# A change to a kernel

A Trainium2 kernel in raw Bass. Each change is traced through the code before it is run; then its result is given, and at the end why.

## The inputs

From the reference program:

~~~python
D_MODEL = 2048
BATCH = 1
SEQ = 256
DEPTH = 2
HEAD_DIM = 128
GRID_W = 64
BLOCK = 128
EPS = 1e-6
A_HEADS = 8
NA_ROWS = 8
NA_COLS = 16
B_Q_HEADS = 8
B_KV_HEADS = 2
AXIAL_THETA = 10000.0
C_Q_HEADS = 12
C_KV_HEADS = 4
C_WINDOW = 128
C_SIDE_BLOCKS = -(-C_WINDOW // BLOCK)
D_DILATIONS = ((128, 1), (512, 4), (2048, 16))
D_GROUPS = len(D_DILATIONS)
D_SLOTS = 4
D_Q_HEADS = D_GROUPS * D_SLOTS
ROPE_THETA = 500000.0
ROPE_DIMS = HEAD_DIM // 4
FFN_HIDDEN = ((-(-8 * D_MODEL // 3)) + 255) // 256 * 256
N_EVEN = (DEPTH + 1) // 2
N_ODD = DEPTH // 2
AB_IN = (3 * A_HEADS + B_Q_HEADS + 2 * B_KV_HEADS) * HEAD_DIM
AB_OUT = (A_HEADS + B_Q_HEADS) * HEAD_DIM
CD_IN = (C_Q_HEADS + 2 * C_KV_HEADS + D_Q_HEADS + 2 * D_SLOTS) * HEAD_DIM
CD_OUT = (C_Q_HEADS + D_SLOTS) * HEAD_DIM
kernel_name = "hybrid_natten_axial_window_dilated_encoder"
_drawn_inputs = setup_inputs
def setup_inputs(seed: int = 0) -> dict:
    key = jax.random.key(seed)
    ks = jax.random.split(key, 20)
    nrm = lambda k, shape, sc: jax.random.normal(k, shape, jnp.float32) * sc
    gain = lambda k, shape: 1.0 + 0.05 * jax.random.normal(k, shape, jnp.float32)
    return {
        "x": nrm(ks[0], (BATCH, SEQ, D_MODEL), 1.0),
        "attn_norm": gain(ks[1], (DEPTH, D_MODEL)),
        "ffn_norm": gain(ks[2], (DEPTH, D_MODEL)),
        "ab_w_in": nrm(ks[3], (N_EVEN, D_MODEL, AB_IN), D_MODEL ** -0.5),
        "ab_w_out": nrm(ks[4], (N_EVEN, AB_OUT, D_MODEL), AB_OUT ** -0.5),
        "a_q_norm": gain(ks[5], (N_EVEN, HEAD_DIM)),
        "a_k_norm": gain(ks[6], (N_EVEN, HEAD_DIM)),
        "a_rpb": nrm(ks[7], (N_EVEN, A_HEADS, 2 * NA_ROWS - 1, 2 * NA_COLS - 1), 0.5),
        "b_q_norm": gain(ks[8], (N_EVEN, HEAD_DIM)),
        "b_k_norm": gain(ks[9], (N_EVEN, HEAD_DIM)),
        "cd_w_in": nrm(ks[10], (N_ODD, D_MODEL, CD_IN), D_MODEL ** -0.5),
        "cd_w_out": nrm(ks[11], (N_ODD, CD_OUT, D_MODEL), CD_OUT ** -0.5),
        "c_q_norm": gain(ks[12], (N_ODD, HEAD_DIM)),
        "c_k_norm": gain(ks[13], (N_ODD, HEAD_DIM)),
        "c_sink": nrm(ks[14], (N_ODD, C_Q_HEADS), 0.5),
        "d_q_norm": gain(ks[15], (N_ODD, HEAD_DIM)),
        "d_k_norm": gain(ks[16], (N_ODD, HEAD_DIM)),
        "w_gate": nrm(ks[17], (DEPTH, D_MODEL, FFN_HIDDEN), D_MODEL ** -0.5),
        "w_up": nrm(ks[18], (DEPTH, D_MODEL, FFN_HIDDEN), D_MODEL ** -0.5),
        "w_down": nrm(ks[19], (DEPTH, FFN_HIDDEN, D_MODEL), FFN_HIDDEN ** -0.5),
    }
def setup_inputs(seed=0):
    import zlib
    import numpy as np
    out = dict(_drawn_inputs(seed))
    spreads = {}
    factors = {'attn_norm': 2.739,
     'a_q_norm': 5.45,
     'a_k_norm': 6.192,
     'b_q_norm': 8.0,
     'b_k_norm': 8.0,
     'c_q_norm': 8.0,
     'c_k_norm': 8.0,
     'c_sink': 8.0,
     'd_q_norm': 8.0,
     'd_k_norm': 8.0}
    for name, (base, spread) in spreads.items():
        noise = np.random.default_rng([zlib.crc32(name.encode()), seed]).standard_normal(out[name].shape)
        drawn = base * np.exp(spread * noise) if base else spread * noise
        out[name] = __import__('jax').numpy.asarray(drawn.astype(out[name].dtype))
    for name, factor in factors.items():
        out[name] = (out[name] * factor).astype(out[name].dtype)
    return out
~~~

## The kernel

This version passes the check below. Parts that the changes do not touch are left out, as marked.

~~~python
from contextlib import ExitStack
import concourse.bass as bass
from concourse import mybir
F32 = mybir.dt.float32
F32R = mybir.dt.float32r
BF16 = mybir.dt.bfloat16
ALU = mybir.AluOpType
ACT = mybir.ActivationFunctionType
AX = mybir.AxisListType
P = 128
SEQ = 256
TOK = SEQ // P
D_MODEL = 2048
FFN = 5632
DH = 128
N = 512
KC = D_MODEL // P
HC = FFN // P
XT = D_MODEL // N
HT = FFN // N
EPS = 1e-6
SCALE = DH ** -0.5
RING = 4
LEAD = RING - 1
UC = 2
KU = KC // UC
DOWN_UNITS = [(k, 2) for k in range(0, 20, 2)] + [(k, 1) for k in range(20, 24)] + [(k, 2) for k in range(24, HC, 2)]
DU = len(DOWN_UNITS)
assert DU % RING == 0 and KU % RING == 0 and sum(n for _, n in DOWN_UNITS) == HC
AB_TILES = [(8, "kv_b", 0), (6, "q_b", 0), (7, "q_b", 4), (0, "q_a", 0), (2, "k_a", 0), (4, "v_a", 0),
            (1, "q_a", 4), (3, "k_a", 4), (5, "v_a", 4)]
CD_TILES = [(8, "k_d", 0), (5, "q_d", 0), (6, "q_d", 4), (7, "q_d", 8), (3, "k_c", 0), (4, "v_c", 0),
            (0, "q_c", 0), (1, "q_c", 4), (2, "q_c", 8), (9, "v_d", 0)]
AB_ITEMS = ([("b", h, 25 + 2 * h, 30 + 2 * h, 32 + 2 * h) for h in range(8)]
            + [("a", h, t, t + 4, t + 6) for h, t in enumerate((48, 50, 52, 54, 72, 73, 74, 75))])
CD_ITEMS = ([("d", s, 41 + 4 * s, 46 + 4 * s, 82 + s) for s in range(4)]
            + [("c", h, t, t + 4, t + (6 if h < 4 else 5)) for h, t in enumerate(
                (65, 67, 69, 71, 73, 74, 75, 76, 81, 82, 83, 84))])
AB_CHUNKS = list(range(8, 16)) + list(range(8))
CD_CHUNKS = list(range(8)) + list(range(12, 16)) + list(range(8, 12))
CHUNK_OF = {"a": 0, "b": 8, "c": 0, "d": 12}
MASK_OF = {"c": 0, "d": 1}
OUT_UNITS = [(n, k) for half in range(2) for n in range(2) for k in range(4 * half, 4 * half + 4)]
OUT_UNITS += [(n, k) for n in range(2, XT) for k in range(KU)]
OUT_END = [max(i for i, (tile, _) in enumerate(OUT_UNITS) if tile == n) for n in range(XT)]
PAIR_UNITS = 2 * KU
# ... lines 47 to 62 left out
        self.finished = finished_before
        self.finish_rank = {}
# ... lines 65 to 82 left out
    def exp_tick(self, n):
        kind, _, at, *_ = self.items[n]
        return at + (3 if kind == "d" else 2)
    def qk_tick(self, p, after):
        return KU * (p + 1) + after
    def tile_of(self, kind, head):
        for p, (_, k, h0) in enumerate(self.tiles):
            if k == kind and h0 <= head < h0 + 4:
                return p
        raise KeyError((kind, head))
def plan():
    ph, u, a, b, f, th = {}, 0, 0, 0, 0, 2 * XT
    mixers = []
    heads = qk = finished = 0
    last_users = {}
    for layer, (tiles, items, chunks) in enumerate(((AB_TILES, AB_ITEMS, AB_CHUNKS), (CD_TILES, CD_ITEMS, CD_CHUNKS))):
# ... lines 99 to 102 left out
        heads, qk, finished = heads + len(items), qk + len(m.qk_tiles), finished + len(m.finish_rank)
# ... lines 104 to 114 left out
    def __init__(self, eng, sem):
        self.eng, self.sem, self.n = eng, sem, 0
    def then(self, ins):
        self.n += 1
        ins.then_inc(self.sem, 1)
        self.eng.wait_ge(self.sem, self.n)
def encoder(nc, x, attn_gain, ffn_gain, ab_w_in, ab_w_out, a_gain, a_bias, b_gain, cd_w_in, cd_w_out,
            cd_gain, cd_gain_rot, sink, w_gate, w_up, w_down, ident, ident16, masks, axial, partial, out):
    ph, mixers, n_units = plan()
    with ExitStack() as ctx:
        def sb(name, shape, dt=F32, c=ctx):
            return c.enter_context(nc.sbuf_tensor(name, shape, dt))
        def sem(name):
            return ctx.enter_context(nc.semaphore(name))
        psum = ctx.enter_context(nc.psum_tensor("psum", [P, 8, N], F32))
        ACC = [psum[:, 0:2, :], psum[:, 2:4, :]]
        SCORES = 2
        TBANK = 5
        OBANK = 7
        sb("front_pad", [P, 480])
        x_res = sb("x_res", [P, TOK, D_MODEL])
        xt_hi = sb("xt_hi", [P, KC, SEQ], F32R)
# ... lines 137 to 142 left out
        turn_sb = sb("turn_sb", [P, 4, SEQ])
        land_sb = sb("land_sb", [P, 4, TOK, 4, 32])
# ... lines 145 to 211 left out
        t_read = [sem("t0_read"), sem("t1_read")]
        turned = sem("turned")
        tile_split = sem("tile_split")
        x_stored = sem("x_stored")
# ... lines 216 to 225 left out
        gain_ready = sem("gain_ready")
        qk_ready = sem("qk_ready")
        l_full = sem("l_full")
        biased = sem("biased")
# ... lines 230 to 238 left out
        def t_bank(f):
            return psum[:, TBANK + f % 2, :].rearrange("p (c t) -> p c t", c=2)
        def wait_read(eng, *fills):
            for f in fills:
                eng.wait_ge(t_read[f % 2], f // 2 + 1)
        def o_bank():
            return psum[:, OBANK, 0:SEQ]
        def heads_of(s, n):
            return s[:, :, 0:n * DH].rearrange("p t (h d) -> p t h d", d=DH)
        def keys_tensor(kind):
            return {"kv_b": kt_b, "k_a": kt_a, "k_c": kt_c, "k_d": kt_d}[kind]
        def query_tile(kind, h0):
            return {"q_b": qt_b, "q_a": qt_a, "q_c": qt_c, "q_d": qt_d}[kind][:, h0 // 4]
        def query(kind, h, tok):
            return {"a": qt_a, "b": qt_b, "c": qt_c, "d": qt_d}[kind][:, h // 4, tok, h % 4, :]
        def keys(kind, h):
            kt = {"a": kt_a, "b": kt_b, "c": kt_c, "d": kt_d}[kind]
            return kt[:, h // 4, :, :, h % 4, :].rearrange("p a t i -> p t a i")
        def pt_of(layer, n):
            if layer == 0:
                return ab_pt[:, n % 2]
            return d_pt[:, n] if n < 4 else cd_pt[:, n % 2]
        def residual_use(layer, name, n):
            p = ph[name, layer]
            if name == "down":
                return 0, n + p["a"]
            return (1, p["b"]) if n == 1 else (0, p["a"] + max(n - 1, 0))
        def residual_units(layer, name, n):
            p = ph[name, layer]
            return p["u"] + (OUT_END[n] + 1 if name == "out" else (n + 1) * DU)
        def wait_residual(eng, layer, name, n):
            pair, use = residual_use(layer, name, n)
            eng.wait_ge(acc_free[pair], use * 2 + 2)
        def turn_count(layer, name, n):
            return n + (ph[name, layer]["th"] - 2 * XT) // 2 + 1
        def split_count(layer, name, half):
            return ph[name, layer]["th"] - 2 * XT + half + 1
        RES = {("out", 0): 0, ("down", 0): XT, ("out", 1): 2 * XT, ("down", 1): 3 * XT}
        LN_OF = {("out", 0): 1, ("down", 0): 2, ("out", 1): 3}
        GAIN_OF = [0, 2, 1, 3]
        w_in = [ab_w_in, cd_w_in]
        w_out = [ab_w_out, cd_w_out]
        CONST, CONST2 = 16, 16 * 8
        block_dram = nc.dram_tensor("block_dram", (P, 4, TOK * 4 * 32), F32, kind="Internal").ap()
        block = ctx.enter_context(nc.Block())
        @block.sync
        def _(sp):
            def load(u, slot, src, c0, n, cols, first=False):
                if not first:
                    sp.wait_ge(lo_ready, u - RING + 1)
                rows = src[c0 * P:(c0 + n) * P, cols].rearrange("(c p) n -> p c n", p=P)
                sp.dma_start(w_raw[:, slot, 0:n, :], rows).then_inc(w_loaded[slot], 16)
            def load_input(j):
                xv = x.rearrange("(t p) n -> p t n", p=P)
                sp.dma_start(x_res[:, :, j * N:(j + 1) * N], xv[:, :, j * N:(j + 1) * N]).then_inc(x_loaded[j], 16)
            def move_qk(layer, v):
                m = mixers[layer]
                for q, p in enumerate(m.qk_tiles):
                    _, kind, h0 = m.tiles[p]
                    run = TOK * 32 * (2 if kind == "kv_b" else 4)
                    at = m.qk_tick(p, 2) + RING + LEAD + 1
                    if v == at:
                        sp.wait_ge(qk_blocks, m.qk0 + q + 1)
                        sp.dma_start(block_dram[:, :, 0:run], turn_sb[:, :, 0:run]).then_inc(blocks_out, 16)
                    if v == at + 1:
                        sp.wait_ge(blocks_out, 16 * (m.qk0 + q + 1))
                        if kind[0] == "q" and m.finish_rank[p]:
                            sp.wait_ge(qk_ready, m.finish_rank[p])
                        dst = land_sb[:] if kind[0] == "q" else keys_tensor(kind)[:, h0 // 4]
                        dst = dst.rearrange("p a t c i -> p a (t c i)")
                        for b in range(4):
                            src = block_dram[:, b, 0:run].rearrange("(a j) x -> j a x", a=4)
                            sp.dma_start(dst[32 * b:32 * b + 32], src).then_inc(qk_landed, 16)
            constants = [(axial_sb[:], axial, const2_loaded), (b_gain_sb[:], b_gain, const2_loaded),
                         (gain_a[:], a_gain, const2_loaded), (sink_sb[:], sink, const2_loaded),
# ... lines 314 to 318 left out
            for layer in range(2):
                m = mixers[layer]
                for p, (col, _, _) in enumerate(m.tiles):
                    for k in range(KU):
# ... lines 323 to 326 left out
                        load(u, k % RING, w_in[layer], UC * k, UC, slice(col * N, col * N + N), first=u < RING)
                        if RING <= u < RING + len(constants) // 2:
                            for dst, src, loaded in constants[2 * (u - RING):2 * (u - RING) + 2]:
                                sp.dma_start(dst, src).then_inc(loaded, 16)
                for i, (n, k) in enumerate(OUT_UNITS):
                    move_qk(layer, KU * len(m.tiles) + i)
                    load(ph["out", layer]["u"] + i, i % RING, w_out[layer], m.chunks[UC * k], UC,
                         slice(n * N, n * N + N))
# ... lines 335 to 343 left out
        def _(pe):
            def unit(u, slot, hi, lo, chunks, pair, use, first, last):
                pe.wait_ge(lo_ready, u + 1)
                for tok in range(TOK):
# ... lines 348 to 350 left out
                    for c, chunk in enumerate(chunks):
                        acc = ACC[pair][:, tok, :]
                        nc.tensor.matmul(acc, hi[:, chunk, ts], w_hi[:, slot, c, :], start=first and c == 0, stop=False)
                        nc.tensor.matmul(acc, hi[:, chunk, ts], w_lo[:, slot, c, :], start=False, stop=False)
                        end = last and c == len(chunks) - 1
                        mm = nc.tensor.matmul(acc, lo[:, chunk, ts], w_hi[:, slot, c, :], start=False, stop=end)
                    if last and tok == 0:
                        mm.then_inc(acc_done[pair], 1)
                mm.then_inc(unit_used, 1)
            def use_positive(use, tok):
                return not isinstance(use, int) or use > 0
            def wait_t_free(f):
                if f >= 2:
                    wait_read(pe, f - 2)
            def transposes(src, bank):
                for c in range(2):
                    for tok in range(TOK):
                        mm = nc.tensor.transpose(t_bank(bank)[:, c, tok * P:tok * P + P], src(c, tok), ident_sb[:])
                mm.then_inc(t_full, 1)
            def attention(layer, t):
                m = mixers[layer]
                for n, (kind, h, _, at, _) in enumerate(m.items):
                    if t == at:
                        f = m.fill["p", n]
                        pe.wait_ge(probs_ready, m.head0 + n + 1)
                        pe.wait_ge(t_read[0], XT + f)
                        slot = 0 if kind == "d" else n % 3
                        transposes(lambda kt, qt: probs[:, slot, qt, kt * P:kt * P + P], 0)
                for n in m.pv:
                    kind, h, _, _, at = m.items[n]
                    if t == at:
                        r = m.pv_rank[n]
                        pe.wait_ge(t_read[0], XT + m.fill["p", n] + 1)
                        vt = {"a": v_a, "b": v_b, "c": v_c, "d": v_d}[kind]
                        vh = {"a": h, "b": h // 4, "c": h // 3, "d": h}[kind]
                        vp = {"a": m.tile_of("v_a", h) if kind == "a" else 0, "b": 0,
                              "c": m.v_tiles[0], "d": m.v_tiles[-1]}[kind]
                        pe.wait_ge(acc_free[0], TOK * (ph["in", layer]["a"] + vp + 1))
                        if m.head0 + r:
                            pe.wait_ge(ot_ready, m.head0 + r)
                        for kt in range(TOK):
                            mm = nc.tensor.matmul(o_bank(), vt[:, kt, vh * DH:vh * DH + DH],
                                                  pt_of(layer, n)[:, kt, :], start=kt == 0, stop=kt == TOK - 1)
                        mm.then_inc(o_full, 1)
                for n, (kind, h, at, *_) in enumerate(m.items):
                    if t == at:
                        need = {"a": ("k_a", h), "b": ("q_b", h), "c": ("q_c", h), "d": ("q_d", 8 + h)}[kind]
                        p = m.tile_of(*need)
                        pe.wait_ge(qk_ready, m.finish_rank[p] + 1)
                        if kind in "cd" and n in (0, 4):
                            pe.wait_ge(const2_loaded, CONST2)
                        for what, count in m.bank_waits[n].items():
                            pe.wait_ge({"biased": biased, "exp_done": exp_done}[what], count)
                        for g, b in enumerate(m.banks[n]):
                            qh = 4 * g + h
                            kh = {"a": h, "b": h // 4, "c": h // 3, "d": h}[kind]
                            for tok in range(TOK):
                                dst = psum[:, SCORES + b, tok * SEQ:tok * SEQ + SEQ]
                                if kind in "cd":
                                    nc.tensor.matmul(dst, ident16_sb[:], mask_sb[:, MASK_OF[kind] + g, tok, :],
                                                     start=True, stop=False)
                                mm = nc.tensor.matmul(dst, query(kind, qh, tok), keys(kind, kh),
                                                      start=kind in "ab", stop=True)
                        mm.then_inc(l_full, 1)
            def input_transposes(j):
                pe.wait_ge(x_loaded[j], 16)
                for half in range(2):
                    wait_t_free(2 * j + half)
                    transposes(lambda c, tok: x_res[:, tok, (4 * j + 2 * half + c) * P:(4 * j + 2 * half + c + 1) * P],
                               half)
            pe.wait_ge(ident_loaded, 16)
            input_transposes(0)
            for layer in range(2):
                m, pi, po, pu, pd = mixers[layer], *(ph[s, layer] for s in ("in", "out", "up", "down"))
                for p in range(len(m.tiles)):
                    for k in range(KU):
                        t = KU * p + k
                        if layer == 0 and p == 0 and k % 2 == 0 and k // 2 + 1 < XT:
                            input_transposes(k // 2 + 1)
                        if p == 0:
                            if layer == 0:
                                wait_read(pe, k)
                            else:
                                pe.wait_ge(tile_split, split_count(0, "down", k))
                        unit(pi["u"] + t, k % RING, xt_hi, xt_lo, (2 * k, 2 * k + 1), 0, pi["a"] + p, k == 0, k == KU - 1)
                        attention(layer, t)
                for i, (n, k) in enumerate(OUT_UNITS):
# ... lines 438 to 443 left out
                    if i < PAIR_UNITS:
                        attention(layer, KU * len(m.tiles) + i)
                def up_tile(i, first):
                    for half in range(2):
                        for k in range(KU):
                            if first and half == 0:
                                pe.wait_ge(tile_split, split_count(layer, "out", k))
                            unit(i * (2 * KU) + (pu["u"] + half * KU + k), k % RING, xt_hi, xt_lo, (2 * k, 2 * k + 1),
                                 half, i + (pu["a"] if half == 0 else pu["b"]), k == 0, k == KU - 1)
                up_tile(0, True)
                with pe.Fori(0, HT - 1) as j:
                    up_tile(j + 1, False)
                def down_tile(n, first):
                    for k, (c0, nch) in enumerate(DOWN_UNITS):
                        if first:
                            pe.wait_ge(tile_split, split_count(layer, "up", (c0 + nch - 1) // 2))
                        unit(n * DU + (pd["u"] + k), k % RING, ht_hi, ht_lo, range(c0, c0 + nch), 0, n + pd["a"],
                             k == 0, k == DU - 1)
# ... lines 462 to 465 left out
        def _(act):
            def split(u, slot, n=UC, ring_full=True):
                act.wait_ge(w_loaded[slot], loads(u, slot))
                if ring_full:
                    act.wait_ge(unit_used, u - RING + 1)
                nc.scalar.activation(w_hi[:, slot, 0:n, :], w_raw[:, slot, 0:n, :], ACT.Copy).then_inc(hi_ready, 1)
            def loads(u, slot):
                if isinstance(u, int):
                    return 16 * (u // RING + 1)
                return u * (16 // RING) + 16 - (16 // RING) * slot
            def tok_done(pair, tok, uses, units):
                if tok == 0:
                    act.wait_ge(acc_done[pair], uses)
                else:
                    act.wait_ge(unit_used, units)
            def fill_to_xt(f_count, bank, chunk, gain, gain_col):
                act.wait_ge(t_full, f_count)
                for c in range(2):
                    ins = nc.scalar.activation(chunk_of(xt_hi, chunk, c), t_bank(bank)[:, c, :], ACT.Copy,
                                               scale=gain_of(gain, gain_col, c))
                ins.then_inc(t_hi, 1)
            def chunk_of(t, chunk, c):
                return t[:, bass.ds(chunk + c, 1), :].rearrange("p c t -> p (c t)")
            def gain_of(gain, col, c):
                return gain_x[:, gain, bass.ds(col + c, 1)]
            def residual_ssq(layer, name, n):
                wait_residual(act, layer, name, n)
                act.wait_ge(ssq_done, n + XT * LN_OF[name, layer])
                for tok in range(TOK):
                    ins = nc.scalar.activation(stage[2][:, tok, :], stage[0][:, tok, :], ACT.Square,
                                               accum_out=ssq[:, tok, bass.ds(n, 1)])
                ins.then_inc(ssq_done, 1)
            def residual_hi(layer, name, n):
                gain = GAIN_OF[LN_OF[name, layer]]
                act.wait_ge(turned, turn_count(layer, name, n))
                for half in range(2):
                    for c in range(2):
                        ins = nc.scalar.activation(chunk_of(xt_hi, n * 4 + 2 * half, c), turn_sb[:, 2 * half + c, :],
                                                   ACT.Copy, scale=gain_of(gain, n * 4 + 2 * half, c))
                    ins.then_inc(t_hi, 1)
            def store(n):
                dst = out.rearrange("(t p) n -> p t n", p=P)
                for tok in range(TOK):
                    act.wait_ge(acc_free[0], n * 2 + (2 * ph["down", 1]["a"] + tok + 1))
                    act.dma_start(dst[:, tok, bass.ds(n * N, N)], stage[0][:, tok, :]).then_inc(stored, 16)
            def silu(layer, i):
                pu = ph["up", layer]
                for tok in range(TOK):
                    tok_done(0, tok, i + (pu["a"] + 1), i * (2 * KU) + (pu["u"] + KU))
                    ins = nc.scalar.activation(stage[0][:, tok, :], ACC[0][:, tok, :], ACT.Silu,
                                               scale=rstd[:, 2 * layer + 1, tok:tok + 1])
                    ins.then_inc(acc_free[0], 1)
            def hidden_hi(layer, i):
                act.wait_ge(turned, turn_count(layer, "up", i))
                for half in range(2):
                    nc.scalar.activation(ht_hi[:, bass.ds(i * 4 + 2 * half, 2), :], turn_sb[:, 2 * half:2 * half + 2, :],
                                         ACT.Copy).then_inc(t_hi, 1)
            def evacuate(layer, p):
                m, pi = mixers[layer], ph["in", layer]
                _, kind, h0 = m.tiles[p]
                if p == 0:
                    act.wait_ge(rstd_ready, 2 * layer + 1)
# ... lines 528 to 530 left out
                for tok in range(TOK):
# ... lines 532 to 534 left out
                    if kind == "kv_b":
                        nc.scalar.activation(v_b[:, tok, :], acc[:, 2 * DH:], ACT.Copy, scale=scale)
                        nc.scalar.activation(stage[0][:, tok, 0:2 * DH], acc[:, 0:2 * DH], ACT.Copy,
                                             scale=scale).then_inc(acc_free[0], 1)
                    elif kind[0] == "v":
                        dst = {"v_a": v_a, "v_c": v_c, "v_d": v_d}[kind][:, tok, h0 * DH:h0 * DH + N]
                        nc.scalar.activation(dst, acc, ACT.Copy, scale=scale).then_inc(acc_free[0], 1)
                    else:
                        nc.scalar.activation(stage[0][:, tok, :], acc, ACT.Copy, scale=scale).then_inc(acc_free[0], 1)
            def attention(layer, t):
                m = mixers[layer]
                for n in m.pv:
                    kind, h, _, _, at = m.items[n]
                    if t == at + 1:
                        r = m.pv_rank[n]
                        act.wait_ge(o_full, m.head0 + r + 1)
                        nc.scalar.activation(ht_hi[:, CHUNK_OF[kind] + h, :], o_bank(),
                                             ACT.Copy).then_inc(ot_hi_ready, 1)
                for q, p in enumerate(m.qk_tiles):
                    _, kind, h0 = m.tiles[p]
                    cols = 2 * DH if kind == "kv_b" else N
                    if t == m.qk_tick(p, 0):
                        act.wait_ge(acc_free[0], 2 * (ph["in", layer]["a"] + p + 1))
                        nc.scalar.activation(stage[1][:, :, 0:cols], stage[0][:, :, 0:cols],
                                             ACT.Square).then_inc(sq_ready, 1)
                    if t == m.qk_tick(p, 8 if kind[-1] != "a" else 7) and p in m.finish_rank:
                        act.wait_ge(qk_landed, 64 * (m.qk0 + q + 1))
                        if kind != "k_a":
                            dst = query_tile(kind, h0).rearrange("p t c (a i) -> p (t c) a i", a=4)
                            src = land_sb[:].rearrange("p a t c i -> p (t c) a i")
                            nc.scalar.activation(dst, src, ACT.Copy).then_inc(qk_ready, 1)
                            continue
                        tile = kt_a[:, h0 // 4].rearrange("p a t c i -> p (a t c i)")
                        if h0 == 0:
                            act.wait_ge(const2_loaded, CONST2)
                            nc.scalar.activation(gain_qk[:], gain_a[:, 0:1], ACT.Copy,
                                                 scale=gain_a[:, 1:2]).then_inc(gain_ready, 1)
                            act.wait_ge(gain_ready, 1)
                        nc.scalar.activation(tile, tile, ACT.Copy, scale=gain_qk[:]).then_inc(qk_ready, 1)
                for n, (kind, h, _, at, _) in enumerate(m.items):
                    if t == at + 1:
                        f = m.fill["p", n]
                        act.wait_ge(t_full, 2 * XT + f + 1)
                        if kind != "d" and n >= (2 if layer == 0 else 6):
                            act.wait_ge(o_full, m.head0 + m.pv_rank[n - 2] + 1)
                        nc.scalar.activation(pt_of(layer, n), t_bank(0), ACT.Copy).then_inc(t_read[0], 1)
                for n, (kind, h, at, *_) in enumerate(m.items):
                    if t == m.exp_tick(n):
                        act.wait_ge(negmax_ready, m.head0 + n + 1)
                        banks = m.banks[n]
                        s = n % 4
                        for tok in range(TOK):
                            bias, den = negmax[:, s, tok:tok + 1], denom[:, s, tok:tok + 1]
                            if kind == "d":
                                src = psum[:, SCORES:SCORES + 3, tok * SEQ:tok * SEQ + SEQ]
                                ins = nc.scalar.activation(probs[:, :, tok, :], src, ACT.Exp, bias=bias, scale=SCALE,
                                                           accum_out=den)
                            elif kind == "a":
                                ins = nc.scalar.activation(probs[:, n % 3, tok, :], logit_sb[:, n % 2, tok, :], ACT.Exp,
                                                           bias=bias, accum_out=den)
                            else:
                                src = psum[:, SCORES + banks[0], tok * SEQ:tok * SEQ + SEQ]
                                ins = nc.scalar.activation(probs[:, n % 3, tok, :], src, ACT.Exp, bias=bias, scale=SCALE,
                                                           accum_out=den)
                        if kind == "c":
                            ins = nc.scalar.activation(sinkexp[:, s, :], negmax[:, s, :], ACT.Exp, bias=sink_sb[:, h:h + 1])
                        ins.then_inc(exp_done, 1)
                        if kind == "a" and h + 2 < 8:
                            act.dma_start(bias_sb[:, h % 2], a_bias[h + 2]).then_inc(bias_loaded[h % 2], 16)
# ... lines 604 to 606 left out
            def input_hi(j):
                for half in range(2):
                    fill_to_xt(2 * j + half + 1, half, 4 * j + 2 * half, 0, 4 * j + 2 * half)
            def input_ssq(j):
                act.wait_ge(x_loaded[j], 16)
                if j:
                    act.wait_ge(ssq_done, j)
                for tok in range(TOK):
                    ins = nc.scalar.activation(stage[2][:, tok, :], x_res[:, tok, j * N:(j + 1) * N], ACT.Square,
                                               accum_out=ssq[:, tok, j:j + 1])
                ins.then_inc(ssq_done, 1)
            for layer in range(2):
                m, pi, po, pu, pd = mixers[layer], *(ph[s, layer] for s in ("in", "out", "up", "down"))
                for p in range(len(m.tiles)):
                    for k in range(KU):
                        u = pi["u"] + KU * p + k
                        if k == LEAD and p:
                            evacuate(layer, p - 1)
                        if layer == 0 and p == 0 and k % 2 == 0:
                            input_hi(k // 2)
                        split(u, k % RING, ring_full=u >= RING)
                        if layer == 0 and p == 0 and k % 2 == 1:
                            input_ssq(k // 2)
                        attention(layer, KU * p + k - LEAD)
                        if layer == 1 and p == 0 and k == LEAD + 3:
                            residual_hi(0, "down", XT - 1)
                        if layer == 1 and p == 0 and k == LEAD + 2:
                            residual_ssq(0, "down", XT - 1)
                            act.wait_ge(unit_used, pi["u"])
                            act.dma_start(partial_sb[:], partial).then_inc(cd_const_loaded, 16)
                            act.dma_start(cd_gain_sb[:], cd_gain).then_inc(cd_const_loaded, 16)
                for i in range(len(OUT_UNITS)):
                    if i == LEAD:
                        evacuate(layer, len(m.tiles) - 1)
                    split(po["u"] + i, i % RING)
                    if i < PAIR_UNITS:
                        attention(layer, KU * len(m.tiles) + i - LEAD)
                    for n in range(XT - 1):
                        if i == OUT_END[n] + (5 if n == 0 else 7):
                            residual_hi(layer, "out", n)
                        if i == OUT_END[n] + 6:
                            residual_ssq(layer, "out", n)
                def up_tile(i, first):
                    for half in range(2):
                        for k in range(KU):
                            if half == 1 and k == LEAD:
                                if first:
                                    act.wait_ge(rstd_ready, 2 * layer + 2)
                                    act.wait_ge(x_stored, RES["down", layer] + 1)
                                silu(layer, i)
                            split(i * (2 * KU) + (pu["u"] + half * KU + k), k % RING)
                            if first and half == 0 and k == LEAD + 2:
                                residual_ssq(layer, "out", XT - 1)
                            if first and half == 0 and k == LEAD + 3:
                                residual_hi(layer, "out", XT - 1)
                            if not first and half == 0 and k == LEAD + 3:
                                hidden_hi(layer, i - 1)
                up_tile(0, True)
                with act.Fori(0, HT - 1) as j:
                    up_tile(j + 1, False)
                def down_tile(n, first):
                    for k, (_, nch) in enumerate(DOWN_UNITS):
                        split(n * DU + (pd["u"] + k), k % RING, nch)
                        if first:
                            if k == LEAD + 3:
                                hidden_hi(layer, HT - 1)
                        elif layer == 0:
                            if k == LEAD + 2:
                                residual_ssq(layer, "down", n - 1)
                            if k == LEAD + 3:
                                residual_hi(layer, "down", n - 1)
                        elif k == LEAD + 1:
                            store(n - 1)
                down_tile(0, True)
# ... lines 681 to 685 left out
        def _(dve):
            step = Steps(dve, dve_step)
            def split(u, slot, n=UC):
                dve.wait_ge(hi_ready, u + 1)
                nc.vector.tensor_tensor(w_lo[:, slot, 0:n, :], w_raw[:, slot, 0:n, :],
                                        w_hi[:, slot, 0:n, :].bitcast(F32), ALU.subtract).then_inc(lo_ready, 1)
            def tok_done(pair, tok, uses, units):
                if tok == 0:
                    dve.wait_ge(acc_done[pair], uses)
                else:
                    dve.wait_ge(unit_used, units)
            def fill_to_xt(hi_count, bank, chunk, gain, gain_col):
                dve.wait_ge(t_hi, hi_count)
                for c in range(2):
                    hi = xt_hi[:, bass.ds(chunk + c, 1), :].rearrange("p c t -> p (c t)")
                    lo = xt_lo[:, bass.ds(chunk + c, 1), :].rearrange("p c t -> p (c t)")
                    ins = nc.vector.scalar_tensor_tensor(out=lo, in0=t_bank(bank)[:, c, :],
                                                         scalar=gain_x[:, gain, bass.ds(gain_col + c, 1)],
                                                         in1=hi.bitcast(F32), op0=ALU.mult, op1=ALU.subtract)
                ins.then_inc(t_read[bank], 1)
            def residual_add(layer, name, n):
                if (name, layer) == ("down", 1):
                    dve.wait_ge(x_stored, RES[name, layer] + 1)
                    dve.wait_ge(stored, n * (16 * TOK) + 16 * TOK)
                else:
                    dve.wait_ge(x_stored, n + (RES[name, layer] + 1))
                    dve.wait_ge(ssq_done, n + XT * LN_OF[name, layer])
                pair, use = residual_use(layer, name, n)
                for tok in range(TOK):
                    tok_done(pair, tok, use + 1, residual_units(layer, name, n))
                    ins = nc.vector.tensor_tensor(stage[0][:, tok, :], ACC[pair][:, tok, :],
                                                  x_res[:, tok, bass.ds(n * N, N)], ALU.add)
                    ins.then_inc(acc_free[pair], 1)
            def turn(layer, name, n, q):
                if q == 0:
                    dve.wait_ge(t_hi, n * 2 + ph[name, layer]["th"])
                    if name == "up":
                        dve.wait_ge(acc_free[1], n * 2 + (2 * ph[name, layer]["b"] + 2))
                    else:
                        wait_residual(dve, layer, name, n)
                    if name == "out":
                        dve.wait_ge(qk_landed, 64 * (mixers[layer].qk0 + len(mixers[layer].qk_tiles)))
                src = stage[1 if name == "up" else 0][:].rearrange("p t (c r j) -> p r c t j", c=4, r=4)
                dst = turn_sb[:].rearrange("p c (t q i) -> p q c t i", t=TOK, q=4)
                for r in range(4):
                    ins = nc.vector.transpose(dst[32 * r:32 * r + 32, q], src[32 * q:32 * q + 32, r])
                if q == 3:
                    ins.then_inc(turned, 1)
            def residual_lo(layer, name, n):
                gain = GAIN_OF[LN_OF[name, layer]]
                dve.wait_ge(turned, turn_count(layer, name, n))
                for half in range(2):
                    dve.wait_ge(t_hi, n * 2 + (ph[name, layer]["th"] + half + 1))
                    for c in range(2):
                        hi = xt_hi[:, bass.ds(n * 4 + 2 * half + c, 1), :].rearrange("p c t -> p (c t)")
                        lo = xt_lo[:, bass.ds(n * 4 + 2 * half + c, 1), :].rearrange("p c t -> p (c t)")
                        ins = nc.vector.scalar_tensor_tensor(out=lo, in0=turn_sb[:, 2 * half + c, :],
                                                             scalar=gain_x[:, gain, bass.ds(n * 4 + 2 * half + c, 1)],
                                                             in1=hi.bitcast(F32), op0=ALU.mult, op1=ALU.subtract)
                    ins.then_inc(tile_split, 1)
            def mean_square(ln):
                dve.wait_ge(ssq_done, XT * (ln + 1))
                nc.vector.tensor_reduce(msq[:], ssq[:], AX.X, ALU.add).then_inc(msq_ready, 1)
            def hidden(layer, i):
                pu = ph["up", layer]
                dve.wait_ge(acc_free[0], i * 2 + (2 * pu["a"] + 2))
                for tok in range(TOK):
                    tok_done(1, tok, i + (pu["b"] + 1), (i + 1) * (2 * KU) + pu["u"])
                    ins = nc.vector.scalar_tensor_tensor(out=stage[1][:, tok, :], in0=ACC[1][:, tok, :],
                                                         scalar=rstd[:, 2 * layer + 1, tok:tok + 1],
                                                         in1=stage[0][:, tok, :], op0=ALU.mult, op1=ALU.mult)
                    ins.then_inc(acc_free[1], 1)
            def hidden_lo(layer, i):
                dve.wait_ge(turned, turn_count(layer, "up", i))
                for half in range(2):
                    dve.wait_ge(t_hi, i * 2 + (ph["up", layer]["th"] + half + 1))
                    cs = bass.ds(i * 4 + 2 * half, 2)
                    ins = nc.vector.tensor_tensor(ht_lo[:, cs, :], turn_sb[:, 2 * half:2 * half + 2, :],
                                                  ht_hi[:, cs, :].bitcast(F32), ALU.subtract)
                    ins.then_inc(tile_split, 1)
            def rotate_axial(which):
# ... lines 767 to 770 left out
                for tok in range(TOK):
                    for s in range(2):
                        pair = "p h (a s j) -> p h a s j"
                        dst = n0[:, tok].rearrange(pair, a=2, s=2)[:, :, :, s, :]
                        src = n2[:, tok].rearrange(pair, a=2, s=2)[:, :, :, 1 - s, :]
                        sin = axial_sb[:, 2 * which + 1, tok].rearrange("p (a s j) -> p a s j", a=2, s=2)[:, :, s, :]
                        ins = nc.vector.tensor_tensor(dst, src, sin.unsqueeze(1).broadcast_to([P, nh, 2, DH // 4]),
                                                      ALU.mult)
                step.then(ins)
# ... lines 780 to 793 left out
            def blocks(layer, q, kind):
                m = mixers[layer]
                dve.wait_ge(qk_normed, m.qk0 + q + 1)
                if m.qk0 + q:
                    dve.wait_ge(qk_landed, 64 * (m.qk0 + q))
                if kind == "kv_b":
                    for tok in range(TOK):
                        dst = turn_sb[:, :, 64 * tok:64 * tok + 64].rearrange("p b (c i) -> p c b i", c=2)
                        ins = nc.vector.transpose(dst, stage[0][:, tok, 0:2 * DH].rearrange("p (c b j) -> p c b j", c=2, b=4))
                else:
                    src = stage[2 if kind in ("q_a", "k_a") else 0]
                    dst = turn_sb[:].rearrange("p b (g i) -> p g b i", g=TOK * 4)
                    ins = nc.vector.transpose(dst, src[:].rearrange("p t (c b j) -> p (t c) b j", c=4, b=4))
                ins.then_inc(qk_blocks, 1)
            def attention(layer, t):
                m = mixers[layer]
                for n in m.pv:
                    kind, h, _, _, at = m.items[n]
# ... lines 812 to 887 left out
            def input_lo(j):
                for half in range(2):
                    fill_to_xt(2 * j + half + 1, half, 4 * j + 2 * half, 0, 4 * j + 2 * half)
            for layer in range(2):
                m, pi, po, pu, pd = mixers[layer], *(ph[s, layer] for s in ("in", "out", "up", "down"))
                for p in range(len(m.tiles)):
                    for k in range(KU):
                        if layer == 1 and p == 0 and k == LEAD - 1:
# ... lines 896 to 902 left out
                        if layer == 1 and p == 0 and LEAD - 1 <= k < LEAD + 3:
                            turn(0, "down", XT - 1, k - LEAD + 1)
                        if layer == 0 and p == 1 and k == 0:
                            dve.wait_ge(const2_loaded, CONST2)
                            step.then(nc.vector.tensor_scalar(neg_sink[:], sink_sb[:], -1.0, None, ALU.mult))
                            g = b_gain_sb[:].unsqueeze(2).broadcast_to([P, 4, TOK, DH])
                            step.then(nc.vector.tensor_tensor(axial_sb[:], axial_sb[:], g, ALU.mult))
                        if layer == 1 and p == 0 and k == LEAD + 3:
                            residual_lo(0, "down", XT - 1)
                            mean_square(2)
                        if layer == 1 and p == 0 and k == LEAD + 4:
                            dve.wait_ge(cd_const_loaded, 32)
                            g = cd_rot_sb[:].rearrange("p w k d -> p (w k) d").unsqueeze(2).broadcast_to([P, 8, TOK, 32])
                            tab = partial_sb[:].rearrange("p w k t d -> p (w k) t d")
                            step.then(nc.vector.tensor_tensor(tab, tab, g, ALU.mult))
                for i in range(len(OUT_UNITS)):
                    for n in range(XT - 1):
                        if i == OUT_END[n] + LEAD:
                            residual_add(layer, "out", n)
                    split(po["u"] + i, i % RING)
                    if i < PAIR_UNITS:
                        attention(layer, KU * len(m.tiles) + i - LEAD)
                    for n in range(XT - 1):
                        late = i - OUT_END[n] - LEAD
                        if n == 0 and 0 <= late < 2:
                            turn(layer, "out", n, 2 * late)
                            turn(layer, "out", n, 2 * late + 1)
                        elif n and 0 <= late < 4:
                            turn(layer, "out", n, late)
                        if late == (3 if n == 0 else 5):
                            residual_lo(layer, "out", n)
                def up_tile(i, first):
                    for half in range(2):
                        for k in range(KU):
                            if half == 0 and k == LEAD - 1:
                                if first:
                                    residual_add(layer, "out", XT - 1)
                                else:
                                    hidden(layer, i - 1)
                            split(i * (2 * KU) + (pu["u"] + half * KU + k), k % RING)
                            if half == 0 and LEAD - 1 <= k < LEAD + 3:
                                if first:
                                    turn(layer, "out", XT - 1, k - LEAD + 1)
                                else:
                                    turn(layer, "up", i - 1, k - LEAD + 1)
                            if half == 0 and k == LEAD + 4 and not first:
                                hidden_lo(layer, i - 1)
                            if first and half == 0 and k == LEAD + 3:
                                residual_lo(layer, "out", XT - 1)
                                mean_square(2 * layer + 1)
                up_tile(0, True)
                with dve.Fori(0, HT - 1) as j:
                    up_tile(j + 1, False)
                def down_tile(n, first):
                    for k, (_, nch) in enumerate(DOWN_UNITS):
# ... lines 958 to 963 left out
                        if LEAD - 1 <= k < LEAD + 3:
                            if first:
                                turn(layer, "up", HT - 1, k - LEAD + 1)
                            elif layer == 0:
                                turn(layer, "down", n - 1, k - LEAD + 1)
                        if k == LEAD + 4:
                            if first:
                                hidden_lo(layer, HT - 1)
                            elif layer == 0:
                                residual_lo(layer, "down", n - 1)
                down_tile(0, True)
# ... lines 975 to 978 left out
        def _(pool):
# ... lines 980 to 983 left out
            def norm_rstd(ln):
                pool.wait_ge(msq_ready, ln + 1)
                step.then(nc.gpsimd.tensor_scalar(msq_eps[:], msq[:], 1.0 / D_MODEL, EPS, ALU.mult, ALU.add))
                nc.gpsimd.tensor_tensor(rstd[:, ln], msq_eps[:], minus_half[:, 0:TOK], ALU.pow).then_inc(rstd_ready, 1)
            def head_rstds(layer):
                m = mixers[layer]
                for q in range(len(m.qk_tiles)):
                    nh = 2 if m.tiles[m.qk_tiles[q]][1] == "kv_b" else 4
                    for tok in range(TOK):
                        pool.wait_ge(hssq_ready, TOK * (m.qk0 + q) + tok + 1)
                        step.then(nc.gpsimd.tensor_scalar(head_eps[:, tok, 0:nh], head_ssq[:, tok, 0:nh], 1.0 / DH, EPS,
                                                          ALU.mult, ALU.add))
                        nc.gpsimd.tensor_tensor(head_rstd[:, tok, 0:nh], head_eps[:, tok, 0:nh], minus_half[:, 0:nh],
                                                ALU.pow).then_inc(hrstd_ready, 1)
            def keep_residual(layer, name):
                if name == "out":
                    for n in range(XT):
                        wait_residual(pool, layer, name, n)
                        nc.gpsimd.tensor_copy(x_res[:, :, n * N:n * N + N], stage[0][:]).then_inc(x_stored, 1)
                    return
                with pool.Fori(0, XT) as n:
                    wait_residual(pool, layer, name, n)
                    nc.gpsimd.tensor_copy(x_res[:, :, bass.ds(n * N, N)], stage[0][:]).then_inc(x_stored, 1)
# ... lines 1007 to 1015 left out
def rope_tables(pos, dims, theta):
    import numpy as np
    half = dims // 2
    inv = np.exp((-np.log(theta) * np.arange(half) * (2.0 / dims))).astype(np.float32)
    ang = (pos.astype(np.float32)[:, None] * inv[None, :]).astype(np.float32).astype(np.float64)
    cos, sin = np.cos(ang), np.sin(ang)
    return (np.concatenate([cos, cos], 1).astype(np.float32), np.concatenate([-sin, sin], 1).astype(np.float32))
def kernel(**inputs):
    import numpy as np
# ... lines 1025 to 1030 left out
    def bcast(v):
        return np.ascontiguousarray(np.broadcast_to(v[None], (P,) + v.shape))
    def by_partition(t):
        return np.ascontiguousarray(np.moveaxis(t.reshape(TOK, P, *t.shape[1:]), 0, 1))
    r, c = pos // cols, pos % cols
    start_r = np.clip(r - kr // 2, 0, rows_n - kr)
# ... lines 1037 to 1076 left out
    for name, v in arrays.items():
        feeds[f"in_{name}"] = np.ascontiguousarray(v)
        args.append(nc.dram_tensor(f"in_{name}", v.shape, mb.dt.from_np(v.dtype), kind="ExternalInput").ap())
    out = nc.dram_tensor("out", (SEQ, D_MODEL), mb.dt.float32, kind="ExternalOutput").ap()
# ... lines 1081 to 1084 left out
~~~

## The check

Each version is built for the chip and then run in the instruction-level simulator with its race detector on. The run must end, and the outputs must be finite and agree with the reference within bounds. A version can fail by a data race, a semaphore race, a deadlock, NaN or inf, wrong values, a read of memory that it has not written, or a refusal by the build. The simulator fills memory that was never written with NaN and refuses most reads of bytes that still belong to an earlier tile.

## Change 1, to the kernel above

~~~diff
--- before.py
+++ after.py
@@ -269,6 +269,10 @@
         def wait_residual(eng, layer, name, n):
             pair, use = residual_use(layer, name, n)
             eng.wait_ge(acc_free[pair], use * 2 + 2)
+        def turn_tile(name, n):
+            if name == "out" and isinstance(n, int) and n == 0:
+                return land_sb[:].rearrange("p a t c i -> p (a t c i)").rearrange("p (c s) -> p c s", c=4)
+            return turn_sb[:]
         def turn_count(layer, name, n):
             return n + (ph[name, layer]["th"] - 2 * XT) // 2 + 1
         def split_count(layer, name, half):
@@ -500,7 +504,7 @@
                 act.wait_ge(turned, turn_count(layer, name, n))
                 for half in range(2):
                     for c in range(2):
-                        ins = nc.scalar.activation(chunk_of(xt_hi, n * 4 + 2 * half, c), turn_sb[:, 2 * half + c, :],
+                        ins = nc.scalar.activation(chunk_of(xt_hi, n * 4 + 2 * half, c), turn_tile(name, n)[:, 2 * half + c, :],
                                                    ACT.Copy, scale=gain_of(gain, n * 4 + 2 * half, c))
                     ins.then_inc(t_hi, 1)
             def store(n):
@@ -642,7 +646,7 @@
                     if i < PAIR_UNITS:
                         attention(layer, KU * len(m.tiles) + i - LEAD)
                     for n in range(XT - 1):
-                        if i == OUT_END[n] + (5 if n == 0 else 7):
+                        if i == OUT_END[n] + 7:
                             residual_hi(layer, "out", n)
                         if i == OUT_END[n] + 6:
                             residual_ssq(layer, "out", n)
@@ -710,6 +714,8 @@
                 else:
                     dve.wait_ge(x_stored, n + (RES[name, layer] + 1))
                     dve.wait_ge(ssq_done, n + XT * LN_OF[name, layer])
+                if name == "out" and n == 1:
+                    dve.wait_ge(turned, turn_count(layer, name, 0))
                 pair, use = residual_use(layer, name, n)
                 for tok in range(TOK):
                     tok_done(pair, tok, use + 1, residual_units(layer, name, n))
@@ -725,8 +731,9 @@
                         wait_residual(dve, layer, name, n)
                     if name == "out":
                         dve.wait_ge(qk_landed, 64 * (mixers[layer].qk0 + len(mixers[layer].qk_tiles)))
+                        dve.wait_ge(qk_ready, mixers[layer].finished + len(mixers[layer].finish_rank))
                 src = stage[1 if name == "up" else 0][:].rearrange("p t (c r j) -> p r c t j", c=4, r=4)
-                dst = turn_sb[:].rearrange("p c (t q i) -> p q c t i", t=TOK, q=4)
+                dst = turn_tile(name, n).rearrange("p c (t q i) -> p q c t i", t=TOK, q=4)
                 for r in range(4):
                     ins = nc.vector.transpose(dst[32 * r:32 * r + 32, q], src[32 * q:32 * q + 32, r])
                 if q == 3:
@@ -739,7 +746,7 @@
                     for c in range(2):
                         hi = xt_hi[:, bass.ds(n * 4 + 2 * half + c, 1), :].rearrange("p c t -> p (c t)")
                         lo = xt_lo[:, bass.ds(n * 4 + 2 * half + c, 1), :].rearrange("p c t -> p (c t)")
-                        ins = nc.vector.scalar_tensor_tensor(out=lo, in0=turn_sb[:, 2 * half + c, :],
+                        ins = nc.vector.scalar_tensor_tensor(out=lo, in0=turn_tile(name, n)[:, 2 * half + c, :],
                                                              scalar=gain_x[:, gain, bass.ds(n * 4 + 2 * half + c, 1)],
                                                              in1=hi.bitcast(F32), op0=ALU.mult, op1=ALU.subtract)
                     ins.then_inc(tile_split, 1)
@@ -924,12 +931,9 @@
                         attention(layer, KU * len(m.tiles) + i - LEAD)
                     for n in range(XT - 1):
                         late = i - OUT_END[n] - LEAD
-                        if n == 0 and 0 <= late < 2:
-                            turn(layer, "out", n, 2 * late)
-                            turn(layer, "out", n, 2 * late + 1)
-                        elif n and 0 <= late < 4:
+                        if 0 <= late < 4:
                             turn(layer, "out", n, late)
-                        if late == (3 if n == 0 else 5):
+                        if late == 5:
                             residual_lo(layer, "out", n)
                 def up_tile(i, first):
                     for half in range(2):
~~~

### Trace

**1. The hunks, in the diff's order.**
- `turn_tile(name, n)` is added. For "out" with integer n = 0 it gives `land_sb` as [P, 4, 256]; otherwise it gives `turn_sb[:]`.
- `residual_hi` (ACT) reads `turn_tile(name, n)` instead of `turn_sb`.
- ACT's `residual_hi` for "out" n = 0 moves from `OUT_END[0] + 5` to `+ 7`.
- `residual_add` (DVE) for "out" n = 1 gains a wait on `turned`.
- `turn` (DVE) gains a wait on `qk_ready` for "out", and its destination becomes `turn_tile`.
- `residual_lo` (DVE) reads `turn_tile`.
- The DVE loop spreads the n = 0 turns over four units, and `residual_lo` moves from late 3 to late 5.

**2. Unit numbers.** `OUT_UNITS` gives n=0 at i = 0–3 and 8–11, n=1 at 4–7 and 12–15, n=2 at 16–23, n=3 at 24–31, so `OUT_END` = [11, 15, 23, 31].
- DVE, n=0: add at 14, turns q = 0..3 at 14, 15, 16, 17, lo at 19 (17 before).
- DVE, n=1: add at 18, turns at 18–21, lo at 23. DVE, n=2: add at 26, turns 26–29, lo at 31.
- ACT: hi at 18 (16 before), 22, 30; `residual_ssq` at 17, 21, 29.

**3. Shape of the view.** `land_sb` is [P, 4, TOK, 4, 32], which is 4·2·4·32 = 1024 fp32 per partition. Flattened and split with c=4 it gives s = 256, the shape of `turn_sb` [P, 4, SEQ]. The rearrange "p c (t q i)" with t=2, q=4 leaves i=32. Each transpose then writes 32 partitions from `dst[32 * r:32 * r + 32, q]`, with free shape (4, 2, 32), as before. For each n, the writer and both readers select the same buffer: all three call `turn_tile` with the same name and n. Loop variables fail `isinstance(n, int)` and "down" fails the name test, so both stay on `turn_sb`. The new operands are fp32 SBUF starting at partition 0 for the two readers, and `chunk` slices are [P, 256], legal for ACT and DVE. No space is added.

**4. Could a DVE turn overwrite `land_sb` while a query tile is still in it?** The printed writers of `land_sb` are the sync DMAs, which increment `qk_landed`. `turn` waits for `qk_landed` ≥ 64·(qk0 + number of qk tiles), four DMAs of 16 per tile, so all have landed. The printed reader is ACT's copy into `query_tile`, with `.then_inc(qk_ready, 1)`. The new wait is `mixers[layer].finished + len(mixers[layer].finish_rank)`. The printed `self.finished = finished_before` and plan's `finished + len(m.finish_rank)` make that the cumulative total through this layer. It agrees with PE's `m.finish_rank[p] + 1`. Each member of `finish_rank` increments once on ACT, in both the q and `k_a` branches. So every copy has completed before the first transpose.

**5. Can that `qk_ready` wait be unreachable?** In AB the last qk tile is p=7 (`k_a`), finishing at t = 64+7 = 71, reached on ACT at i = 71−72+3 = 2. In CD the last q tile is p=8, t = 72+8 = 80, ACT i = 3. DVE first waits at i = 14. The landing DMA for CD p=8 leaves sync at v = 72+10+1 = 83, its out unit 3. That also precedes anything DVE unit 14 produces, so no cycle closes.

**6. Does the next layer's DMA overwrite `land_sb` before the n=0 residual is read?** Layer 1's first q tile writes `land_sb` after `blocks_out`, which follows `qk_blocks` from DVE. `residual_hi(0)` is counted in `t_hi`, awaited by `residual_lo(0)`; that increments `tile_split`, which PE awaits with `split_count(layer, "out", k)` for the first up tile. All of layer 1's input units follow that on PE, and sync's loads wait on `lo_ready` descending from those units. The reads are ordered well before the new DMA.

**7. Is `stage[0]` overwritten while the n=0 turn still reads it?** Transposes now end at i = 17, and `residual_add` n=1 writes `stage[0]` at i = 18. Formerly `residual_lo(0)` at 17 awaited `turned`; that barrier has moved to 19. The added line `dve.wait_ge(turned, turn_count(layer, name, 0))` restores it: q = 3 increments `turned` on its last transpose. The Trainium skill's PSUM page says that ScalarE, VectorE and GpSimdE queues are strict FIFO, and its page on the Vector engine says that a semaphore makes a same-engine read after a write safe; here, for a write after a read, one is present. The ACT and Pool readers of `stage[0]` remain covered by `ssq_done` and `x_stored`. For ssq, n=1 needs 1 + XT·LN, which `residual_ssq(0)` at ACT i = 17 supplies.

**8. Does the later hi create a cycle?** `turn(n=1, q=0)` at DVE 18 waits `t_hi` ≥ th + 2, from ACT's `residual_hi(0)` at ACT 18. That waits `turned`, issued by DVE at 17, and comes after ACT `split(18)`. That split needs `unit_used` through out unit 14 (u − RING + 1), which needs DVE's split 14, already passed. `split` on DVE at 18 precedes the turn and needs only ACT's split 18, which precedes `residual_hi(0)`. DVE's add at 18 needs ssq at ACT 17, which needs `acc_free` from DVE 14. PE's n=2 units need `acc_free[0]` from DVE 14. No circle appears.

**9. Interleaved lo.** At DVE 19, `residual_lo(0)` reads `land_sb` between turns q=1 and q=2 of n=1, which write `turn_sb`. The buffers are disjoint. Its `t_hi` waits are th+1 and th+2, already met. `tile_split` increments remain in order: n=0 at 19, n=1 at 23, n=2 at 31, so PE's counts keep their meaning. `turned` increments also stay at 17, 21, 29 in order.

**10. `turn_sb` at n=1.** Its earlier readers are the block DMAs, covered by the `qk_landed` wait at q = 0. Then n=2 overwrites `turn_sb` from 26: ACT's `residual_hi(1)` at 22 is closed by `t_hi` ≥ th + 4. DVE's `residual_lo(1)` at 23 precedes the DVE add and its waits, which pass only after ACT work at 21 and 22; its position relative to n=2 is untouched by this change. DVE attention at 14 and 15 runs before that unit's turns, as the loop order shows; its body is partly left out.

**11. Residual values.** The gain column n·4 + 2·half + c and the xt chunk index are unchanged. xt_hi is written later, at ACT 18, while PE's printed consumers wait on `tile_split` in the up phase. Lines 438–443 and the buffer declarations after `land_sb` are left out, so nothing is concluded from them.

**12. Weighing.** No fault follows from the printed lines. The riskiest new access is the DVE transpose into `land_sb` at unit 14; the `qk_ready` wait beside the `qk_landed` wait closes it. Next is the n=1 write of `stage[0]`, closed by the added `turned` wait. The forecast is that the version passes.

Verdict before the run: it passes the check (chance of passing: 88 in 100).

### Result

The version passed the check. It also gave the right result on a Trainium2 chip.

## Why change 1 passed

A near version failed with a data race:

~~~text
RaceCondition: Single-core race (core 0)
WRITE(stage0) without proper synchronization with prior op READ(stage0) which is DVE instruction #272, but this WRITE is only synchronized with DVE instructions through #271.
Prior Instruction I-9928 : DVE StreamTranspose out=[dt.float32@land_sb_set+32:[[1024, 32], [128, 8], [1, 32]]] in=[dt.float32@stage0_set+32768:[[1024, 32], [128, 4], [512, 2], [1, 32]]] 
Current Instruction I-9947 : DVE TensorTensor wait:S[acc1_done]>=1 out=[dt.float32@stage0_set:[[1024, 128], [1, 512]]] in=[dt.float32@psum_set+1024:[[4096, 128], [1, 512]], dt.float32@x_res_set+512:[[4096, 128], [1, 512]]] op=AluOpType.add  update:S[acc1_free]++1
~~~

From that version to this one:

~~~diff
--- before.py
+++ after.py
@@ -715,4 +715,6 @@
                     dve.wait_ge(x_stored, n + (RES[name, layer] + 1))
                     dve.wait_ge(ssq_done, n + XT * LN_OF[name, layer])
+                if name == "out" and n == 1:
+                    dve.wait_ge(turned, turn_count(layer, name, 0))
                 pair, use = residual_use(layer, name, n)
                 for tok in range(TOK):
~~~

The tightest place is the shared buffer `stage[0]`. `turn` for "out" n = 0 reads it in four quarters at out units 14 to 17, and `residual_add` for n = 1 overwrites it at unit 18, both on DVE. Before the change, `residual_lo(0)` ran at unit 17 and its `dve.wait_ge(turned, turn_count(layer, name, 0))` stood ahead of that write. The change moves `residual_lo` to late 5, unit 19, after the write.

The near version lacks only the wait now added in `residual_add`. Its message names exactly this pair: WRITE(stage0) by I-9947, a TensorTensor add on `acc1`, and READ(stage0) by I-9928, a StreamTranspose into `land_sb` from `stage0_set+32768`. 32768 / 1024 = 32, so the source is partition 32, quarter q = 1. The write was synchronised only through #271.

The Trainium skill's Vector engine page says that the drain between two DVE ops does not make a same-engine read after a write safe, and that a semaphore does. The message shows that the check asks the same of a write after a read: queue order on DVE alone did not satisfy it. `turned` is incremented on the last transpose of q = 3, so waiting for it covers all four quarters. The new use of `land_sb` is held by the `qk_ready` wait beside the `qk_landed` wait.

The trace in hindsight. The forecast was right. Step 7 decided it: the barrier in `residual_lo(0)` leaves unit 17 for 19, and the added `turned` wait restores it, as the near run confirms.

Step 9 is false in "between turns q=1 and q=2 of n=1": at unit 19 the n loop reaches `residual_lo(0)` before `turn` q=1, so it stands between q=0 and q=1. The buffers differ either way. It is also false that the `turned` increments "stay" at 17: for n = 0 the increment moved from unit 15 to unit 17, because the old code issued q = 2 and q = 3 together at late 1. The order of the increments is unchanged.

Step 10 leaves DVE's read of `turn_sb` by `residual_lo(1)` as "untouched"; `wait_residual` in `turn` at q == 0 closes it.

Step 8's claim about PE's `acc_free[0]` and step 4's about `finish_rank` rest on left-out lines. The pass settles both doubts in the simulator, and the chip result was right.

To carry over. When a consumer that carries a wait is moved later on an in-order engine, look for a later write on that same engine which relied on that wait, and check that another semaphore wait now covers the last read.
